# A change to a kernel

A Trainium2 kernel in raw Bass. Each change is traced through the code before it is run; then its result is given, and at the end why.

## The inputs

From the reference program:

~~~python
D_MODEL = 1024
BATCH = 1
SEQ = 256
DEPTH = 1
GRID_W = 64
CTX_LEN = 256
HEAD_DIM = 64
ATTN_HEADS = 8
ATTN_KV_HEADS = 2
GQA_GROUP = ATTN_HEADS // ATTN_KV_HEADS
RET_HEADS = 8
ATTN_WIDTH = ATTN_HEADS * HEAD_DIM
KV_WIDTH = ATTN_KV_HEADS * HEAD_DIM
RET_WIDTH = RET_HEADS * HEAD_DIM
MIX_WIDTH = ATTN_WIDTH + RET_WIDTH
IN_PROJ_WIDTH = ATTN_WIDTH + 2 * KV_WIDTH + 4 * RET_WIDTH
SPLITS = (ATTN_WIDTH, ATTN_WIDTH + KV_WIDTH, ATTN_WIDTH + 2 * KV_WIDTH,
          ATTN_WIDTH + 2 * KV_WIDTH + RET_WIDTH, ATTN_WIDTH + 2 * KV_WIDTH + 2 * RET_WIDTH,
          ATTN_WIDTH + 2 * KV_WIDTH + 3 * RET_WIDTH)
FFN_HIDDEN = -(-8 * D_MODEL // (3 * 256)) * 256
N_MOD = 6
QBLOCK = 128
RET_CHUNK = 128
ROPE_BASE = 10000.0
ATTN_SCALE = HEAD_DIM ** -0.5
EPS = 1e-6
D_MIX = D_MODEL
HGRN_W = D_MIX // 2
CONV_W = D_MIX - HGRN_W
HGRN_HEADS = 4
HGRN_DV = HGRN_W // HGRN_HEADS
HGRN_DK = 128
HGRN_F = HGRN_HEADS * HGRN_DK
CONV_GROUPS = 8
CONV_K = 3
CHUNK = 64
def setup_inputs(seed=0):
    out = dict(first_inputs(seed))
    for name, value in second_inputs(seed + 1).items():
        if name != "x":
            out[name + "_2"] = value
    return out
def setup_inputs(seed=0):
    import zlib
    import numpy as np
    out = dict(_drawn_inputs(seed))
    spreads = {}
    factors = {'g_post_mix': 2.733,
     'g_post_ffn': 2.841,
     'q_norm_g': 8.0,
     'k_norm_g': 8.0,
     'ffn1_norm_2': 5.902,
     'mix_norm_2': 2.919,
     'lb_param_2': 8.0,
     'hgrn_out_norm_2': 8.0,
     'xattn_norm_2': 8.0,
     'mem_norm_2': 8.0,
     'ffn2_norm_2': 24.046,
     'final_norm_2': 8.085}
    for name, (base, spread) in spreads.items():
        noise = np.random.default_rng([zlib.crc32(name.encode()), seed]).standard_normal(out[name].shape)
        drawn = base * np.exp(spread * noise) if base else spread * noise
        out[name] = __import__('jax').numpy.asarray(drawn.astype(out[name].dtype))
    for name, factor in factors.items():
        out[name] = (out[name] * factor).astype(out[name].dtype)
    return out
~~~

## The kernel

This version passes the check below. Parts that the changes do not touch are left out, as marked.

~~~python
from contextlib import ExitStack
import numpy as np
import concourse.bass as bass
from concourse import mybir
F32 = mybir.dt.float32
F32R = mybir.dt.float32r
I32 = mybir.dt.int32
ALU = mybir.AluOpType
ACT = mybir.ActivationFunctionType
AX = mybir.AxisListType
P = 128
T = 256
TB = T // P
D = 1024
KC = D // P
HD = 64
HEADS = 8
KV_HEADS = 2
GROUP = HEADS // KV_HEADS
PAIRS = HEADS // 2
FFN = 2816
UP = FFN // 256
# ... lines 23 to 27 left out
RING = 3
LEVELS = 7
W_KV = 0
W_IN = W_KV + 8
W_OUT = W_IN + 11
W_UP = [W_OUT + 4, 0, 0]
W_DN = [W_UP[0] + 2 * UP, 0, 0]
# ... lines 35 to 43 left out
N_MOD = 24
MOD_A = 8
STREAM = [("w", W_KV)]
# ... lines 47 to 53 stand in the diff
    for _ in range(IN_MODS[_j]):
        STREAM.append(("mod", _m))
        _m += 1
# ... lines 57 to 63 stand in the diff
_at = 0
for _name, _n in [("g_pre_mix", 8), ("g_post_mix", 8), ("g_pre_ffn", 8), ("g_post_ffn", 8), ("b_mod", 48),
# ... lines 66 to 77 left out
def shape_constants():
    i = np.arange(P, dtype=np.float32)
    ident = np.eye(P, dtype=np.float32)
# ... lines 81 to 91 left out
    cos, sin = np.cos(ang), np.sin(ang)
    tiles = lambda a: a.reshape(TB, P, HD).transpose(1, 0, 2).reshape(P, TB * HD)
# ... lines 94 to 96 left out
    src, dst = np.arange(P)[:, None], np.arange(P)[None, :]
# ... lines 98 to 107 left out
class BankPlan:
# ... lines 109 to 112 left out
    def streamed(self, name, bank):
        self.of[name] = (bank, self.fills[bank], None)
        self.fills[bank] += 1
    def signalled(self, name, bank):
        self.of[name] = (bank, self.fills[bank], self.signals[bank])
        self.fills[bank] += 1
        self.signals[bank] += 1
FIRST_T = [(stage, 2 * half + e) for half in range(2) for stage in ("xT", "ctxT") for e in range(2)]
def plan_banks():
    plan = BankPlan()
    def transposes(stage, n):
        for q in range(n):
            plan.signalled((stage, q), 5 + q % 2)
# ... lines 126 to 134 left out
        for tb in range(TB):
# ... lines 136 to 139 left out
        for tb in range(TB):
            plan.streamed(("kv", c, tb), (c % 2) * 2 + tb)
    plan.streamed("mod_a", 7)
    transposes("keyT", 4)
# ... lines 144 to 150 stand in the diff
    plan.signalled("states", 4)
# ... lines 152 to 170 stand in the diff
    for q in range(4):
        plan.signalled(("gain_row", q), 4 + q % 2)
# ... lines 173 to 179 left out
    for part, banks in [("zf", [0, 1]), ("zq", [2, 3]), ("zi", [0, 1]), ("zc", [2, 3]), ("zu", [0, 1]),
                        ("zb", [2, 3]), ("zg", [0, 1])]:
        for tb, bank in enumerate(banks):
# ... lines 183 to 203 left out
        for tb in range(TB):
# ... lines 205 to 207 left out
        for tb in range(TB):
# ... lines 209 to 211 left out
        for tb in range(TB):
            plan.signalled(("mscores", h, tb), [4, 7][tb])
        plan.signalled(("mprobsT", h), 5 + h % 2)
    for half in range(2):
        for tb in range(TB):
# ... lines 217 to 219 left out
        for tb in range(TB):
# ... lines 221 to 224 left out
def two_blocks_kernel(nc, io):
    plan = plan_banks()
# ... lines 227 to 229 left out
    def sem(name):
        if name not in named:
            named[name] = sems.enter_context(nc.semaphore(name))
        return named[name]
    with sems, stack:
# ... lines 235 to 240 left out
        hT_hi = sb("hT_hi", [P, KC, T], F32R)
        hT_lo = sb("hT_lo", [P, KC, T], F32R)
# ... lines 243 to 258 left out
        ident = fixed[:, 0:P]
# ... lines 260 to 275 left out
        arena = sb("arena", [P, ARENA])
# ... lines 277 to 286 left out
        qaT, kaT = carve(0, PAIRS, T), carve(1024, KV_HEADS, 4 * P)
        qrT = carve(2048, PAIRS, T)
        krT = xn[:].rearrange("p b d -> p (b d)").rearrange("p (h t) -> p h t", t=T)
        acc_a = carve(0, 2, 2, 512)
        const1 = carve(at, N_CONST1); at += N_CONST1
        vr = carve(at, 4, 512); ctx_in = carve(at, TB, D); at += 2048
# ... lines 293 to 298 stand in the diff
        qan = carve(at, TB, 512); at += 1024
# ... lines 300 to 305 stand in the diff
        state = shifted_T[:].rearrange("p a (h c) -> p a h c", c=HD)
        ctx_decay = sb("ctx_decay", [P, 4, HEADS])
        lg_rows = sb("lg_rows", [P, 16])
        lg_pairs = sb("lg_pairs", [P, 8])
# ... lines 310 to 315 left out
        def c1(name, a=0, b=None):
            lo, hi = CONST1[name]
            return const1[:, lo + a:(lo + b if b is not None else hi)]
# ... lines 319 to 341 left out
        bank = [stack.enter_context(nc.psum_tensor(f"bank{b}", [P, 512], F32)) for b in range(8)]
# ... lines 343 to 349 left out
        def free(eng, name):
            b, k, _ = plan.of[name]
            if k:
                eng.wait_ge(bank_read[b], k)
            return bank[b]
        def filled(eng, name):
            b, _, s = plan.of[name]
            eng.wait_ge(bank_full[b], s + 1)
            return bank[b]
        def read_out(eng, name):
            b, k, _ = plan.of[name]
            eng.wait_ge(bank_read[b], k + 1)
        def bank_of(name):
            return bank[plan.of[name][0]]
        def full_sem(name):
            return bank_full[plan.of[name][0]]
        def read_sem(name):
            return bank_read[plan.of[name][0]]
# ... lines 368 to 380 left out
        def product_done(eng, name, c):
# ... lines 382 to 386 left out
            unit = W_DN[name[1]] + UP - 1 if name[0] == "down" else last[name[0]] + step[name[0]] * c
# ... lines 388 to 434 left out
        def _(act):
            chained = [0]
            def chain(ins):
                chained[0] += 1
                ins.then_inc(sem("act_chain"), 1)
                act.wait_ge(sem("act_chain"), chained[0])
            def high_part(v_slot, u_slot, loads, used, waits=True):
                act.wait_ge(raw_ready[u_slot], loads)
                if waits:
                    act.wait_ge(split_used, used)
                act.activation(w_hi[:, v_slot, :], raw[:, u_slot, :], ACT.Copy).then_inc(hi_ready, 1)
            split = [0]
            def split_to(n):
                while split[0] < min(n, N_W):
                    v = split[0]
                    u = RAW_AT[("w", v)]
                    high_part(v % RING, u % RING, 16 * (u // RING + 1), v - RING + 1, v >= RING)
                    split[0] += 1
            def split_behind(p):
# ... lines 454 to 460 stand in the diff
                act.wait_ge(split_used, v + 1)
            norms = [0]
            def norm_stats(src, ready):
# ... lines 464 to 468 left out
                act.activation(xn_junk[0], src[:, 0, :], ACT.Square, accum_out=ssq[:, 0:1]).then_inc(sem("norm_ss_a"), 1)
                act.wait_ge(sem("norm_ss_a"), n + 1)
                act.wait_ge(sem("norm_ss_v"), n + 1)
                act.activation(rms[:, :], ssq[:, :], ACT.Sqrt, scale=1.0 / D, bias=eps[:, 0:1]).then_inc(sem("norm_rms"), 1)
                act.wait_ge(sem("norm_rstd"), n + 1)
            xn_junk = [rows[:, 0, :]]
            def norm_scale(src, dst):
                act.activation(dst[:, 0, :], src[:, 0, :], ACT.Copy, scale=rstd[:, 0:1]).then_inc(sem("xn_a"), 1)
            def split_T(stage, gain=None, shifted=False, hi=hT_hi, n=4, qs=None, first=0):
                for q in qs or range(n):
                    if shifted:
                        act.wait_ge(sem("full_T"), shifts[0] + 1)
                        act.activation(hi[:, 2 * q:2 * q + 2, :], shift_buf(shifts[0]), ACT.Copy).then_inc(sem("T_hi"), 1)
# ... lines 482 to 486 left out
                            .then_inc(sem("T_hi"), 1)
# ... lines 488 to 490 left out
                            .then_inc(sem("T_hi"), 1)
            shifts = [0]
            def copy_out(name, dst, func=ACT.Copy, n=512, scale=1.0):
                act.activation(dst, bank_of(name)[:, 0:n], func, scale=scale).then_inc(read_sem(name), 1)
# ... lines 495 to 507 left out
            for c in range(4):
# ... lines 509 to 512 left out
                for tb in range(TB):
                    dst = (mem_k if c < 2 else memV)[:, tb, (c % 2) * 512:(c % 2 + 1) * 512]
# ... lines 515 to 518 left out
                if c == 2:
                    act.wait_ge(sem("lg_neg"), 2)
                    act.wait_ge(sem("const1_loaded"), 16)
                    for fb in range(2):
                        for jb in range(TB):
                            a = act.activation(ctx_decay[:, 2 * fb + jb, :], lg_rows[:, 8 * fb:8 * fb + 8], ACT.Exp,
                                               scale=c1("ctx_dist", 2 * fb + jb, 2 * fb + jb + 1))
                            a.then_inc(sem("ctx_decay"), 1)
            split_to(W_IN + 1)
            for q in range(4):
                b = filled(act, ("keyT", q))
                act.activation(memKT[:, 2 * q:2 * q + 2, :].rearrange("p a t -> p (a t)"), b[:, :], ACT.Copy)\
                    .then_inc(read_sem(("keyT", q)), 1)
            for n in range(4):
# ... lines 533 to 539 stand in the diff
                    for tile in range(4):
                        copy_out((part, tile), staged[:, tile, :])
# ... lines 542 to 544 left out
                elif part == "kava":
                    for tile in range(4):
                        copy_out((part, tile), kava[:, tile, :], n=256)
# ... lines 548 to 567 stand in the diff
                    half = slice(64 * e, 64 * e + 64)
                    ins = act.activation(krT.rearrange("p (n e) t -> p n e t", e=2)[half, 2 * q:2 * q + 2, e, :],
                                         b[half, :].rearrange("p (n t) -> p n t", t=T), ACT.Copy)
                ins.then_inc(read_sem(("krT", q)), 1)
            b = filled(act, ("kaT", 0))
            for e in range(2):
# ... lines 574 to 584 stand in the diff
                    filled(act, ("probsT", s - 2))
                act.activation(probs[:, s % 2, :], bank_of(("scores", s))[:, :], ACT.Exp, scale=HD ** -0.5,
# ... lines 587 to 616 stand in the diff
            act.wait_ge(sem("ret_var"), 1)
            act.activation(head_rms[:, :], head_ss[:, :], ACT.Sqrt, scale=1.0 / HD, bias=eps[:, 0:1])\
                .then_inc(sem("ret_rms"), 1)
            split_to(W_OUT + 4)
            for q in range(4):
                b = filled(act, ("gain_row", q))
                act.activation(rows[:, q // 2, (q % 2) * 512:(q % 2 + 1) * 512], b[:, :], ACT.Copy)\
                    .then_inc(read_sem(("gain_row", q)), 1)
# ... lines 625 to 635 left out
            def ffn(f):
                up, dn = W_UP[f], W_DN[f]
                def silu_gate(c, before):
                    act.wait_ge(split_used, before)
                    for tb in range(TB):
                        act.activation(gate[:, c % 3, tb, :], bank[(c % 3) * 2 + tb][:, 0:256], ACT.Silu,
                                       scale=rstd[:, tb:tb + 1] if f else 1.0)\
# ... lines 643 to 781 left out
        def _(dve):
            chained = [0]
            def chain(ins):
                chained[0] += 1
                ins.then_inc(sem("dve_chain"), 1)
                dve.wait_ge(sem("dve_chain"), chained[0])
# ... lines 788 to 800 left out
            hi_seen = [0]
# ... lines 802 to 819 left out
                    dve.wait_ge(sem("T_hi"), hi_seen[0])
# ... lines 821 to 829 left out
            def split_T(stage, gain=None, shift=None, hi=hT_hi, lo=hT_lo, n=4, first=0):
# ... lines 831 to 833 left out
                for q in range(n):
                    name = (stage, q)
                    hi_seen[0] += 1
                    dve.wait_ge(sem("T_hi"), hi_seen[0])
                    b = bank_of(name)
                    if gain is None:
                        k = slice(first + 2 * q, first + 2 * q + 2)
                        dve.tensor_tensor(lo[:, k, :], b[:, :].rearrange("p (a t) -> p a t", t=T),
                                          hi[:, k, :].bitcast(F32), ALU.subtract).then_inc(read_sem(name), 1)
                    else:
                        for e in range(2):
                            k = 2 * q + e
                            ins = dve.scalar_tensor_tensor(out=lo[:, k, :], in0=b[:, e * T:(e + 1) * T],
                                                           scalar=gain[:, k:k + 1], in1=hi[:, k, :].bitcast(F32),
                                                           op0=ALU.mult, op1=ALU.subtract)
                        ins.then_inc(read_sem(name), 1)
            ropes = [0]
            def rope(src, cos, sin, dst, n):
                v = src.rearrange("p (h d) -> p h d", d=HD)
                a = rope_a[:, 0:n * HD].rearrange("p (h d) -> p h d", d=HD)
                b = rope_b[:, 0:n * HD].rearrange("p (h d) -> p h d", d=HD)
                dve.tensor_tensor(a, v, over_heads(cos, n, HD), ALU.mult)
                dve.tensor_tensor(b[:, :, 0:HD // 2], v[:, :, HD // 2:HD], over_heads(sin[:, 0:HD // 2], n, HD // 2), ALU.mult)
                chain(dve.tensor_tensor(b[:, :, HD // 2:HD], v[:, :, 0:HD // 2], over_heads(sin[:, HD // 2:HD], n, HD // 2),
                                        ALU.mult))
                if len(dst.shape) == 4:
                    a = a.rearrange("p (k j) d -> p k j d", k=KV_HEADS)
                    b = b.rearrange("p (k j) d -> p k j d", k=KV_HEADS)
                dve.tensor_tensor(dst, a, b, ALU.add).then_inc(sem("rope_done"), 1)
                ropes[0] += 1
                dve.wait_ge(sem("rope_done"), ropes[0])
            heads = lambda ap: ap.rearrange("p (h d) -> p h d", d=HD)
# ... lines 866 to 873 left out
            dve.tensor_scalar(lg_pairs[:, :], lg_pairs[:, :], -1.0, None, ALU.mult).then_inc(sem("lg_neg"), 1)
            def weigh_mod(m):
                u, c, half = RAW_AT[("mod", m)], m // 2, m % 2
                dve.wait_ge(raw_ready[u % RING], 16 * (u // RING + 1))
                if half == 0 and (2 <= c < MOD_A // 2 or c >= MOD_A // 2 + 2):
                    if c - 2 in MOD_STEPS:
                        filled(dve, ("mod_col", c - 2))
                    else:
                        dve.wait_ge(sem("mod_col"), c - 1)
                for k in range(4):
                    w = raw[:, u % RING, k * 512:(k + 1) * 512]
                    for cond in range(2 if m < MOD_A else 1):
                        acc = acc_a[:, c % 2, cond, :] if m < MOD_A else acc_b[:, c % 2, :]
                        s = silu_c[:, 4 * half + k, cond:cond + 1]
                        if half == 0 and k == 0:
                            ins = dve.tensor_scalar(acc, w, s, None, ALU.mult)
                        else:
                            ins = dve.scalar_tensor_tensor(out=acc, in0=w, scalar=s, in1=acc, op0=ALU.mult, op1=ALU.add)
                    if k < 3:
                        chain(ins)
                ins.then_inc(mod_used, 1)
                dve.wait_ge(mod_used, m + 1)
# ... lines 896 to 923 left out
            dve.tensor_tensor(a_mix[:], a_mix[:], heads_bc(col("g_pre_mix"), 8, 2), ALU.mult).then_inc(read_sem("mod_a"), 1)
# ... lines 925 to 940 left out
            for fb in range(2):
                for jb in range(TB):
# ... lines 943 to 949 stand in the diff
            chain(dve.tensor_tensor(sq, kava[:, :, 0:P], kava[:, :, 0:P], ALU.mult))
            dve.reduce_sum(head_ss[:, 0:8], rope_a.rearrange("p (h d) -> p h d", d=HD), AX.X).then_inc(sem("ka_ss"), 1)
# ... lines 952 to 957 left out
            for tile in range(2):
                dve.tensor_tensor(heads(ka_all[:, tile, :]), heads(kava[:, 2 + tile, 0:P]),
# ... lines 960 to 966 stand in the diff
                ins = dve.memset(kaT[other, e, :], 0.0)
            ins.then_inc(sem("keys_padded"), 1)
# ... lines 969 to 977 left out
            for tb in range(TB):
                ins = dve.tensor_tensor(heads(staged[:, tb, :]), heads(staged[:, tb, :]),
                                        heads_bc(head_rstd[:, tb * 8:tb * 8 + 8], HEADS, HD), ALU.mult)
            chain(ins)
# ... lines 982 to 991 stand in the diff
                ins = dve.tensor_copy(state.rearrange("p a (n e) c -> p a n e c", e=2)[half, :, :, e, :],
                                      b[half, :].rearrange("p (a n c) -> p a n c", a=2, c=HD))
            ins.then_inc(read_sem("states"), 1)
            def decay_of(r):
                if r:
                    dve.wait_ge(sem("decay_mat"), r)
                chain(dve.tensor_scalar(decay_arg, c1("fwd_dist"), lg_rows[:, r:r + 1], None, ALU.mult))
                dve.scalar_tensor_tensor(out=decay_arg, in0=c1("bwd_dist"), scalar=lg_rows[:, 8 + r:9 + r], in1=decay_arg,
                                         op0=ALU.mult, op1=ALU.add).then_inc(sem("decay_arg"), 1)
            def negative_max(s, name, n, scale):
                b = filled(dve, name)
                chain(dve.reduce_max(row_max[:, s:s + 1], b[:, 0:n], AX.X))
                dve.tensor_scalar(row_max[:, s:s + 1], row_max[:, s:s + 1], -scale, None, ALU.mult).then_inc(sem("neg_max"), 1)
# ... lines 1005 to 1009 left out
            def mod_column(cs, name):
                b = bank_of(name)
                ins = dve.tensor_tensor(mod[:, 4 * cs[0]:4 * cs[-1] + 4, 0], b[:, 0:4 * len(cs)],
                                        col("b_mod", 4 * cs[0], 4 * cs[-1] + 4), ALU.add)
                ins.then_inc(read_sem(name), 1)
# ... lines 1015 to 1054 stand in the diff
                dve.tensor_tensor(gain_diag[g].rearrange("p (k t) -> p k t", t=P), over_heads(ident, KC, P),
# ... lines 1056 to 1067 stand in the diff
                chain(dve.reduce_sum(row_max[:, tb * 8:tb * 8 + 8], heads(b[:, :]), AX.X))
                chain(dve.tensor_scalar(row_max[:, tb * 8:tb * 8 + 8], row_max[:, tb * 8:tb * 8 + 8], -1.0 / HD, None, ALU.mult))
# ... lines 1070 to 1078 left out
            for tb in range(TB):
                v = xn[:, tb, 512:1024]
                chain(dve.tensor_tensor(heads(v), heads(v), heads_bc(head_rstd[:, tb * 8:tb * 8 + 8], HEADS, HD), ALU.mult))
                dve.tensor_tensor(v, v, silu_gr[:, tb, :], ALU.mult).then_inc(read_sem(("ret", tb)), 1)
            split_T("mixT", n=2, first=4)
            def post_norm(y, name, g):
                for c in range(2):
                    product_done(dve, name, c)
                    dve.tensor_copy(y[:, 1, c * 512:(c + 1) * 512], bank_of((*name, 1, c))[:, :])\
                        .then_inc(read_sem((*name, 1, c)), 1)
# ... lines 1089 to 1263 left out
        def _(pe):
# ... lines 1265 to 1268 left out
            def unit(v, ready, tiles, ks, n, first, last, slot=None):
                pe.wait_ge(split_ready, ready)
                s = v % RING
                for hi, lo, tb, out in tiles:
                    for e, k in enumerate(ks):
                        t = slice(tb * P, (tb + 1) * P)
                        w = slice(e * n, (e + 1) * n)
                        ins = three(out[:, 0:n], hi[:, k, t], lo[:, k, t], w_hi[:, s, w], w_lo[:, s, w],
                                    first and e == 0, last and e == len(ks) - 1)
                ins.then_inc(split_used, 1)
            def project(v, names, tiles=None, halves=(0, 1), ready=None):
                tiles = tiles or [(hT_hi, hT_lo, 0), (hT_hi, hT_lo, 1)]
                for n, half in enumerate(halves):
                    if ready:
                        ready(half)
                    if n == 0:
                        outs = [free(pe, name) for name in names]
# ... lines 1286 to 1302 left out
            def transposes(stage, src, n=4, qs=None):
                for q in qs or range(n):
                    b = free(pe, (stage, q))
                    for e in range(2):
                        for tb in range(TB):
                            ins = pe.transpose(b[:, e * T + tb * P:e * T + (tb + 1) * P],
                                               src[:, tb, (2 * q + e) * P:(2 * q + e + 1) * P], ident)
                    ins.then_inc(full_sem((stage, q)), 1)
# ... lines 1311 to 1320 left out
            def mod_columns_b(c):
                pe.wait_ge(mod_used, 2 * c + 2)
                if c in MOD_STEPS:
                    free(pe, ("mod_col", c))
                    mod_columns(("mod_col", c), c, [acc_b[:, c % 2, :]]).then_inc(full_sem(("mod_col", c)), 1)
                else:
                    mod_columns("mod_b", c, [acc_b[:, c % 2, :]], 4 * (c - 4)).then_inc(sem("mod_col"), 1)
# ... lines 1328 to 1340 left out
            def first_transposes(names):
                for stage, q in names:
# ... lines 1343 to 1346 left out
                                               (xn if stage == "xT" else rows)[:, tb, (2 * q + e) * P:(2 * q + e + 1) * P], ident)
                    ins.then_inc(full_sem((stage, q)), 1)
# ... lines 1349 to 1356 stand in the diff
                            for q in range(2):
                                read_out(pe, (stage, 2 * j + q))
                    if e == 0:
                        outs = [free(pe, (part, t)) for t in range(len(tiles))]
                    if j == 2:
                        free(pe, "mod_b")
                    if 3 <= j < 8:
                        mod_columns_b(MOD_A // 2 + j - 3)
# ... lines 1365 to 1371 stand in the diff
            for fb in range(2):
                for h in range(HEADS):
                    o = b[64 * (h % 2):64 * (h % 2) + 64, fb * 256 + (h // 2) * HD:fb * 256 + (h // 2 + 1) * HD]
                    for jb in range(TB):
# ... lines 1376 to 1390 stand in the diff
            def scores(s):
                h, tb = s // 2, s % 2
                j, kv = h % GROUP, h // GROUP
                b = free(pe, ("scores", s))
                pe.matmul(b[:, :], qaT[:, j, tb * P:(tb + 1) * P], kaT[:, kv, :],
                          start=True, stop=True).then_inc(full_sem(("scores", s)), 1)
# ... lines 1397 to 1406 left out
            def retained(r):
                read_out(pe, ("ret_scores", r))
                pe.wait_ge(sem("q_decayed"), 2 * (r // 2) + 2)
                read_out(pe, "states")
                for ib in range(TB):
                    o = free(pe, ("ret", ib))[:, r * HD:(r + 1) * HD]
                    for jb in range(TB):
                        pe.matmul(o, ret_p[:, r % 2, jb * T + ib * P:jb * T + (ib + 1) * P], vr[:, jb, r * HD:(r + 1) * HD],
                                  start=(jb == 0), stop=False)
                    for fb in range(2):
# ... lines 1417 to 1455 stand in the diff
                b = free(pe, ("gain_row", q))
                pe.matmul(b[:, :], ones, gain_diag[q // 2][:, (q % 2) * 512:(q % 2 + 1) * 512], start=True, stop=True)\
                    .then_inc(full_sem(("gain_row", q)), 1)
            for q in range(2):
                read_out(pe, ("ret", q))
            for q in range(2):
                b = free(pe, ("mixT", q))
                for e in range(2):
                    for tb in range(TB):
                        k = 4 + 2 * q + e
                        ins = pe.transpose(b[:, e * T + tb * P:e * T + (tb + 1) * P], xn[:, tb, k * P:(k + 1) * P], ident)
# ... lines 1467 to 1473 stand in the diff
                    for half in range(2):
                        if inputs:
# ... lines 1476 to 1680 left out
    kr, vr, qa, qr, gr = (cut(w_in, at) for at in (1280, 1792, 0, 768, 2304))
# ... lines 1682 to 1693 left out
    units = {"w": w, "mod": mods}
# ... lines 1695 to 1707 left out
    tiles = lambda v: v[0].reshape(TB, P, D).transpose(1, 0, 2)
# ... lines 1709 to 1730 left out
~~~

## The check

Each version is built for the chip and then run in the instruction-level simulator with its race detector on. The run must end, and the outputs must be finite and agree with the reference within bounds. A version can fail by a data race, a semaphore race, a deadlock, NaN or inf, wrong values, a read of memory that it has not written, or a refusal by the build. The simulator fills memory that was never written with NaN and refuses most reads of bytes that still belong to an earlier tile.

## Change 1, to the kernel above

~~~diff
--- before.py
+++ after.py
@@ -47,7 +47,7 @@
 for _v in range(W_KV + 1, W_IN):
     STREAM += [("w", _v), ("mod", _v - W_KV - 1)]
 STREAM.append(("mod", MOD_A - 1))
-IN_MODS = [0, 2, 2, 2, 2, 2, 1, 1, 0, 0, 0]
+IN_MODS = [0, 2, 2, 2, 2, 2, 2, 0, 0, 0, 0]
 _m = MOD_A
 for _j in range(11):
     STREAM.append(("w", W_IN + _j))
@@ -57,7 +57,9 @@
 STREAM += [("mod", m) for m in range(_m, N_MOD)]
 STREAM += [("w", v) for v in range(W_OUT, N_W)]
 MODS_IN = (MOD_A + sum(IN_MODS)) // 2
-MOD_STEPS = {MODS_IN + n: 2 + 2 * n for n in range(N_MOD // 2 - MODS_IN)}
+MOD_STEPS = {MODS_IN + n: 8 + 4 * n for n in range(N_MOD // 2 - MODS_IN)}
+UNIT_STEPS = {1: 7, 4: 8, 7: 9, 10: 10}
+QR_STEP, GR_STEP = 5, 11
 HEAD_UNITS = W_OUT + N_MOD
 RAW_AT = {unit: u for u, unit in enumerate(STREAM)}
 COLS = {}
@@ -144,7 +146,7 @@
     for n, name in enumerate(FIRST_T):
         plan.signalled(name, 4 + n % 4)
     for part, banks in [("kr", [0, 1, 2, 3]), ("vr", [4, 5, 6, 0]), ("kava", [1, 2, 3, 4]),
-                        ("qa", [5, 6]), ("qr", [0, 1]), ("gr", [2, 3])]:
+                        ("qa", [5, 6])]:
         for tile, bank in enumerate(banks):
             plan.streamed((part, tile), bank)
     plan.streamed("mod_b", 7)
@@ -152,19 +154,23 @@
     transposes("krT", 2)
     transposes("kaT", 1)
     transposes("qaT", 2)
-    transposes("qrT", 2)
     for s in range(2 * HEADS):
         plan.signalled(("scores", s), s % 2)
-        if s % 2 == 0:
-            plan.signalled(("ret_scores", s // 2), 3)
+        if UNIT_STEPS.get(s) in (7, 9):
+            for tb in range(TB):
+                plan.streamed(("qr" if UNIT_STEPS[s] == 7 else "gr", tb), 6 + tb)
         plan.signalled(("probsT", s), 2)
         for c, step in MOD_STEPS.items():
             if step == s:
                 plan.signalled(("mod_col", c), 3)
+    for q in range(2):
+        plan.signalled(("qrT", q), 3)
     plan.streamed(("att", 0), 4)
     plan.streamed(("att", 1), 5)
     plan.streamed(("ret", 0), 6)
     plan.streamed(("ret", 1), 7)
+    for r in range(HEADS):
+        plan.signalled(("ret_scores", r), 4 + r % 2)
     for c in range(2):
         for tb in range(TB):
             plan.streamed(("mix_out", tb, c), tb * 2 + c)
@@ -293,6 +299,7 @@
         kava = carve(at, 4, 256); at += 1024
         staged = carve(at, 4, 512); mem_in = carve(at, TB, D)
         decay_arg, decay_mat = carve(at, 384), carve(at + 384, 384)
+        decay_mats = [decay_mat]
         q_dec = carve(at + 768, 2, T); q_decayed = carve(at + 1280, 2, T); at += 2048
         krn = carve(at, TB, 512); y_mix = carve(at, TB, D); at += 1024
         qrn = carve(at, TB, 512); at += 1024
@@ -300,6 +307,7 @@
         gain_diag = [krn.rearrange("p a n -> p (a n)"), qan.rearrange("p a n -> p (a n)")]
         k_fb = carve(at, 2, TB, 512); mem_k = carve(at, TB, D)
         ret_p, probs = carve(at, 2, 2 * T), carve(at + 1024, 2, 512); at += 2048
+        decay_mats.append(probs[:, 0, 0:384])
         rope_a, rope_b = carve(at, 512), carve(at + 512, 512); probsT = carve(at, 2, 4 * P); at += 1024
         silu_gr = carve(at, TB, 512); tables = carve(at, 4, TB * HD); at += 1024
         ka_all = carve(at, 4, P); at += 512
@@ -454,7 +462,7 @@
                 passed = RAW_AT[("w", p + 1)]
                 reach = lambda v: all(STREAM[u][0] == "w" or u < passed for u in range(RAW_AT[("w", v)] - RING + 1))
                 n = p + 1
-                while n < min(p + 1 + RING, W_OUT) and reach(n):
+                while n < min(p + 1 + RING, W_IN + 8) and reach(n):
                     n += 1
                 split_to(n)
             def used(v):
@@ -533,7 +541,7 @@
                 if n == 2:
                     split_to(W_IN + 2)
                 split_T(None, shifted=True, hi=[hT_hi, hcT_hi][n % 2], qs=[2 * (n // 2), 2 * (n // 2) + 1])
-            for part, v, n in [("kr", 0, 2), ("vr", 2, 2), ("kava", 4, 1), ("qa", 5, 2), ("qr", 7, 2), ("gr", 9, 2)]:
+            for part, v, n in [("kr", 0, 2), ("vr", 2, 2), ("kava", 4, 1), ("qa", 5, 2)]:
                 split_behind(W_IN + v + n - 1)
                 used(W_IN + v + n - 1)
                 if part == "kr":
@@ -548,20 +556,13 @@
                     act.wait_ge(sem("ka_ss"), 1)
                     act.activation(head_rms[:, 0:8], head_ss[:, 0:8], ACT.Sqrt, scale=1.0 / HD, bias=eps[:, 0:1])\
                         .then_inc(sem("ka_rms"), 1)
-                elif part == "qa":
+                else:
                     act.wait_ge(sem("kr_done"), 1)
                     for tb in range(TB):
                         copy_out((part, tb), staged[:, tb, :])
                     act.wait_ge(sem("qa_ss"), 1)
                     act.activation(head_rms[:, :], head_ss[:, :], ACT.Sqrt, scale=1.0 / HD, bias=eps[:, 0:1])\
                         .then_inc(sem("qa_rms"), 1)
-                elif part == "qr":
-                    for tb in range(TB):
-                        copy_out((part, tb), staged[:, 2 + tb, :])
-                else:
-                    act.wait_ge(sem("rope_done"), 6)
-                    for tb in range(TB):
-                        copy_out((part, tb), silu_gr[:, tb, :], ACT.Silu)
             for q in range(2):
                 b = filled(act, ("krT", q))
                 for e in range(2):
@@ -574,11 +575,12 @@
                 half = slice(64 * e, 64 * e + 64)
                 ins = act.activation(kaT[half, e, :], b[half, :], ACT.Copy)
             ins.then_inc(read_sem(("kaT", 0)), 1)
-            for name, dst in [("qaT", qaT), ("qrT", qrT)]:
+            def queries_out(name, dst):
                 for q in range(2):
                     b = filled(act, (name, q))
                     act.activation(dst[:, 2 * q:2 * q + 2, :].rearrange("p a t -> p (a t)"), b[:, :], ACT.Copy)\
                         .then_inc(read_sem((name, q)), 1)
+            queries_out("qaT", qaT)
             def attention_probs(s):
                 act.wait_ge(sem("neg_max"), s + 1)
                 if s >= 2:
@@ -587,30 +589,47 @@
                                bias=row_max[:, s:s + 1], accum_out=row_sum[:, s:s + 1]).then_inc(read_sem(("scores", s)), 1)
             attention_probs(0)
             for s in range(2 * HEADS):
-                r = s // 2
                 if s + 1 < 2 * HEADS:
                     attention_probs(s + 1)
-                if s == 2 * HEADS - 3:
-                    split_to(W_OUT + RING)
-                if s % 2 == 0:
-                    act.wait_ge(sem("decay_arg"), r + 1)
-                    if r:
-                        read_out(act, ("ret_scores", r - 1))
-                    act.activation(decay_mat, decay_arg, ACT.Exp).then_inc(sem("decay_mat"), 1)
-                    if r % 2 == 0:
-                        if r:
-                            act.wait_ge(sem("q_decayed"), r)
-                        act.activation(q_dec[:, 0, :], c1("from_start"), ACT.Exp, scale=lg_pairs[:, r // 2:r // 2 + 1])
-                        act.activation(q_dec[:, 1, :], c1("to_end"), ACT.Exp, scale=lg_pairs[:, 4 + r // 2:5 + r // 2])\
-                            .then_inc(sem("q_dec"), 1)
                 b = filled(act, ("probsT", s))
                 if s >= 2:
                     act.wait_ge(sem("att_step"), s - 1)
                 act.activation(probsT[:, s % 2, :], b[:, :], ACT.Copy).then_inc(read_sem(("probsT", s)), 1)
+                if s - 1 in UNIT_STEPS:
+                    split_to(min(W_IN + UNIT_STEPS[s - 1] + 1 + RING, W_OUT))
+                if s == QR_STEP:
+                    used(W_IN + 8)
+                    for tb in range(TB):
+                        copy_out(("qr", tb), staged[:, 2 + tb, :])
+                if s == GR_STEP:
+                    act.wait_ge(sem("rope_done"), 6)
+                    used(W_IN + 10)
+                    for tb in range(TB):
+                        copy_out(("gr", tb), silu_gr[:, tb, :], ACT.Silu)
+                if s == 2 * HEADS - 3:
+                    split_to(W_OUT + RING)
+            queries_out("qrT", qrT)
+            def decays(r):
+                act.wait_ge(sem("decay_arg"), r + 1)
+                if r >= 2:
+                    read_out(act, ("ret_scores", r - 2))
+                act.activation(decay_mats[r % 2], decay_arg, ACT.Exp).then_inc(sem("decay_mat"), 1)
+            def query_decays(r):
+                if r:
+                    act.wait_ge(sem("q_decayed"), r)
+                act.activation(q_dec[:, 0, :], c1("from_start"), ACT.Exp, scale=lg_pairs[:, r // 2:r // 2 + 1])
+                act.activation(q_dec[:, 1, :], c1("to_end"), ACT.Exp, scale=lg_pairs[:, 4 + r // 2:5 + r // 2])\
+                    .then_inc(sem("q_dec"), 1)
+            decays(0)
+            query_decays(0)
             act.wait_ge(sem("att_step"), 2 * HEADS)
             for tb in range(TB):
                 act.activation(hT_hi[:, 0:4, tb * P:(tb + 1) * P], bank_of(("att", tb))[:, :].rearrange("p (a t) -> p a t", t=P),
                                ACT.Copy).then_inc(sem("T_hi"), 1)
+            for r in range(1, HEADS):
+                decays(r)
+                if r % 2 == 0:
+                    query_decays(r)
             for tb in range(TB):
                 act.wait_ge(sem("ret_centred"), tb + 1)
                 act.activation(probs[:, tb, :], xn[:, tb, 512:1024], ACT.Square).then_inc(sem("ret_sq"), 1)
@@ -943,7 +962,7 @@
                     ins = dve.tensor_tensor(heads(k_fb[:, fb, jb, :]), heads(staged[:, 2 + jb, :]),
                                             heads_bc(ctx_decay[:, 2 * fb + jb, :], HEADS, HD), ALU.mult)
             ins.then_inc(sem("kr_done"), 1)
-            for m in range(MOD_A + 4, MOD_A + 10):
+            for m in range(MOD_A + 4, MOD_A + 8):
                 weigh_mod(m)
             read_out(dve, ("kava", 3))
             sq = rope_a.rearrange("p (a b) -> p a b", b=P)
@@ -960,7 +979,7 @@
                                   over_heads(col("qk_gain", HD, 2 * HD), KV_HEADS, HD), ALU.mult)
                 rope(kava[:, tile, 0:P], tables[:, 2, tile * HD:(tile + 1) * HD], tables[:, 3, tile * HD:(tile + 1) * HD],
                      heads(ka_all[:, 2 + tile, :]), KV_HEADS)
-            for m in range(MOD_A + 10, 2 * MODS_IN):
+            for m in range(MOD_A + 8, MOD_A + 10):
                 weigh_mod(m)
             for e in range(2):
                 other = slice(64 * (1 - e), 64 * (1 - e) + 64)
@@ -982,10 +1001,8 @@
             for tb in range(TB):
                 rope(staged[:, tb, :], tables[:, 0, tb * HD:(tb + 1) * HD], tables[:, 1, tb * HD:(tb + 1) * HD],
                      qan[:, tb, :].rearrange("p (j k d) -> p k j d", k=KV_HEADS, d=HD), HEADS)
-            read_out(dve, ("qr", 1))
-            for tb in range(TB):
-                rope(staged[:, 2 + tb, :], c1("rope_cos", tb * HD, (tb + 1) * HD), c1("rope_sin", tb * HD, (tb + 1) * HD),
-                     heads(qrn[:, tb, :]), HEADS)
+            for m in range(MOD_A + 10, 2 * MODS_IN):
+                weigh_mod(m)
             b = filled(dve, "states")
             for e in range(2):
                 half = slice(64 * e, 64 * e + 64)
@@ -1015,40 +1032,54 @@
                 read_out(dve, name)
             dve.wait_ge(sem("mod_col"), MODS_IN)
             mod_column(list(range(MOD_A // 2, MODS_IN)), "mod_b")
-            decay_of(0)
+            def retention_queries():
+                read_out(dve, ("qr", 1))
+                for tb in range(TB):
+                    rope(staged[:, 2 + tb, :], c1("rope_cos", tb * HD, (tb + 1) * HD), c1("rope_sin", tb * HD, (tb + 1) * HD),
+                         heads(qrn[:, tb, :]), HEADS)
             negative_max(0, ("scores", 0), 512, HD ** -0.5)
             for s in range(2 * HEADS):
-                r = s // 2
                 if s + 1 < 2 * HEADS:
                     negative_max(s + 1, ("scores", s + 1), 512, HD ** -0.5)
                 normalise(s)
-                if s % 2 == 0:
-                    dve.wait_ge(sem("decay_mat"), r + 1)
-                    chain(dve.tensor_tensor(decay_mat[:, P:2 * P], decay_mat[:, P:2 * P], ident, ALU.add))
-                    b = filled(dve, ("ret_scores", r))
-                    if r >= 2:
-                        dve.wait_ge(sem("ret_step"), r - 1)
-                    for jb in range(TB):
-                        ins = dve.scalar_tensor_tensor(out=ret_p[:, r % 2, jb * T:(jb + 1) * T], in0=b[:, jb * T:(jb + 1) * T],
-                                                       scalar=HD ** -0.5, in1=decay_mat[:, (1 - jb) * P:(3 - jb) * P],
-                                                       op0=ALU.mult, op1=ALU.mult)
-                    ins.then_inc(read_sem(("ret_scores", r)), 1)
-                    if r % 2 == 0:
-                        dve.wait_ge(sem("q_dec"), r // 2 + 1)
-                        read_out(dve, ("qrT", 1))
-                        if r:
-                            dve.wait_ge(sem("ret_step"), r)
-                        for fb in range(2):
-                            dve.tensor_tensor(q_decayed[:, fb, :], qrT[:, r // 2, :], q_dec[:, fb, :], ALU.mult)\
-                                .then_inc(sem("q_decayed"), 1)
-                    if r < HEADS - 1:
-                        decay_of(r + 1)
                 for c, step in MOD_STEPS.items():
                     if s in (step - 2, step - 1):
                         weigh_mod(2 * c + s - step + 2)
                     elif step == s:
                         filled(dve, ("mod_col", c))
                         mod_column([c], ("mod_col", c))
+                if s == QR_STEP + 4:
+                    retention_queries()
+                if s == 2 * HEADS - 2:
+                    decay_of(0)
+            for tb in range(TB):
+                hi_seen[0] += 1
+                dve.wait_ge(sem("T_hi"), hi_seen[0])
+                t = slice(tb * P, (tb + 1) * P)
+                dve.tensor_tensor(hT_lo[:, 0:4, t], bank_of(("att", tb))[:, :].rearrange("p (a t) -> p a t", t=P),
+                                  hT_hi[:, 0:4, t].bitcast(F32), ALU.subtract).then_inc(read_sem(("att", tb)), 1)
+            for r in range(HEADS):
+                if r % 2 == 0:
+                    dve.wait_ge(sem("q_dec"), r // 2 + 1)
+                    read_out(dve, ("qrT", 1))
+                    if r:
+                        dve.wait_ge(sem("ret_step"), r)
+                    for fb in range(2):
+                        dve.tensor_tensor(q_decayed[:, fb, :], qrT[:, r // 2, :], q_dec[:, fb, :], ALU.mult)\
+                            .then_inc(sem("q_decayed"), 1)
+                dve.wait_ge(sem("decay_mat"), r + 1)
+                m = decay_mats[r % 2]
+                chain(dve.tensor_tensor(m[:, P:2 * P], m[:, P:2 * P], ident, ALU.add))
+                b = filled(dve, ("ret_scores", r))
+                if r >= 2:
+                    dve.wait_ge(sem("ret_step"), r - 1)
+                for jb in range(TB):
+                    ins = dve.scalar_tensor_tensor(out=ret_p[:, r % 2, jb * T:(jb + 1) * T], in0=b[:, jb * T:(jb + 1) * T],
+                                                   scalar=HD ** -0.5, in1=m[:, (1 - jb) * P:(3 - jb) * P],
+                                                   op0=ALU.mult, op1=ALU.mult)
+                ins.then_inc(read_sem(("ret_scores", r)), 1)
+                if r < HEADS - 1:
+                    decay_of(r + 1)
             dve.tensor_tensor(gain_col[:, 0, :], mod[:, 16:24, 0], col("g_post_mix"), ALU.mult)
             chain(dve.tensor_tensor(gain_col[:, 1, :], mod[:, 40:48, 0], col("g_post_ffn"), ALU.mult))
             for g in range(2):
@@ -1056,12 +1087,6 @@
                                   heads_bc(gain_col[:, g, :], KC, P), ALU.mult).then_inc(sem("gain_diag"), 1)
             chain(dve.tensor_scalar(a_ffn[:, :], mod[:, 32:40, 0], 1.0, None, ALU.add))
             chain(dve.tensor_tensor(a_ffn[:, :], a_ffn[:, :], col("g_pre_ffn"), ALU.mult))
-            for tb in range(TB):
-                hi_seen[0] += 1
-                dve.wait_ge(sem("T_hi"), hi_seen[0])
-                t = slice(tb * P, (tb + 1) * P)
-                dve.tensor_tensor(hT_lo[:, 0:4, t], bank_of(("att", tb))[:, :].rearrange("p (a t) -> p a t", t=P),
-                                  hT_hi[:, 0:4, t].bitcast(F32), ALU.subtract).then_inc(read_sem(("att", tb)), 1)
             dve.wait_ge(sem("ret_step"), HEADS)
             for tb in range(TB):
                 b = bank_of(("ret", tb))
@@ -1349,8 +1374,7 @@
             first_transposes(FIRST_T)
             both = [(hT_hi, hT_lo, 0), (hT_hi, hT_lo, 1), (hcT_hi, hcT_lo, 0), (hcT_hi, hcT_lo, 1)]
             j = 0
-            for part, units, tiles in [("kr", 2, both), ("vr", 2, both), ("kava", 1, both), ("qa", 2, both[:2]),
-                                       ("qr", 2, both[:2]), ("gr", 2, both[:2])]:
+            for part, units, tiles in [("kr", 2, both), ("vr", 2, both), ("kava", 1, both), ("qa", 2, both[:2])]:
                 for e in range(units):
                     if j < 2:
                         for stage in ("xT", "ctxT"):
@@ -1365,7 +1389,8 @@
                     ks, n = (range(4 * e, 4 * e + 4), 512) if units == 2 else (range(8), 256)
                     unit(W_IN + j, W_IN + j + 1, [(*t, o) for t, o in zip(tiles, outs)], ks, n, e == 0, e == units - 1)
                     j += 1
-            mod_columns_b(MODS_IN - 1)
+            for c in range(MOD_A // 2 + 4, MODS_IN):
+                mod_columns_b(c)
             pe.wait_ge(sem("kr_done"), 1)
             read_out(pe, ("vr", 3))
             b = free(pe, "states")
@@ -1376,15 +1401,14 @@
                         ins = pe.matmul(o, k_fb[:, fb, jb, h * HD:(h + 1) * HD], vr[:, 2 + jb, h * HD:(h + 1) * HD],
                                         start=(jb == 0), stop=(jb == 1))
             ins.then_inc(full_sem("states"), 1)
-            pe.wait_ge(sem("rope_done"), 8)
+            pe.wait_ge(sem("rope_done"), 6)
             transposes("krT", krn, 2)
             b = free(pe, ("kaT", 0))
             for tile in range(4):
                 ins = pe.transpose(b[:, tile * P:(tile + 1) * P], ka_all[:, tile, :], ident)
             ins.then_inc(full_sem(("kaT", 0)), 1)
             transposes("qaT", qan, 2)
-            transposes("qrT", qrn, 2)
-            for name, n in (("krT", 2), ("kaT", 1), ("qaT", 2), ("qrT", 2)):
+            for name, n in (("krT", 2), ("kaT", 1), ("qaT", 2)):
                 for q in range(n):
                     read_out(pe, (name, q))
             pe.wait_ge(sem("keys_padded"), 1)
@@ -1417,39 +1441,53 @@
                         ins = pe.matmul(o, q_decayed[:, fb, ib * P:(ib + 1) * P], state[:, fb, r, :],
                                         start=False, stop=(fb == 1))
                 ins.then_inc(sem("ret_step"), 1)
+            def input_unit(j):
+                part, e = ("qr", "gr")[(j - 7) // 2], (j - 7) % 2
+                outs = [(free(pe, (part, tb)) if e == 0 else bank_of((part, tb))) for tb in range(TB)]
+                unit(W_IN + j, W_IN + j + 1, [(hT_hi, hT_lo, tb, outs[tb]) for tb in range(TB)], range(4 * e, 4 * e + 4), 512,
+                     e == 0, e == 1)
             scores(0)
             for s in range(2 * HEADS):
                 if s + 1 < 2 * HEADS:
                     scores(s + 1)
-                if s % 2 == 0:
-                    r = s // 2
-                    b = free(pe, ("ret_scores", r))
-                    for jb in range(TB):
-                        ins = pe.matmul(b[:, jb * T:(jb + 1) * T], krT[:, r, jb * P:(jb + 1) * P], qrT[:, r // 2, :],
-                                        start=True, stop=True)
-                    ins.then_inc(full_sem(("ret_scores", r)), 1)
                 if s:
                     weighted(s - 1)
+                if s in UNIT_STEPS:
+                    input_unit(UNIT_STEPS[s])
                 pe.wait_ge(sem("probs_ready"), s + 1)
                 b = free(pe, ("probsT", s))
                 for kb in range(4):
                     ins = pe.transpose(b[:, kb * P:(kb + 1) * P], probs[:, s % 2, kb * P:(kb + 1) * P], ident)
                 ins.then_inc(full_sem(("probsT", s)), 1)
-                if s % 2 == 1:
-                    retained(s // 2)
                 for c, step in MOD_STEPS.items():
                     if step == s:
                         mod_columns_b(c)
+                if s == 2 * HEADS - 2:
+                    pe.wait_ge(sem("rope_done"), 8)
+                    for q in range(2):
+                        transposes("qrT", qrn, qs=[q])
             weighted(2 * HEADS - 1)
-            read_out(pe, ("att", 0))
-            read_out(pe, ("att", 1))
-            def mix_out(half):
-                for c in range(2):
-                    v = W_OUT + 2 * half + c
-                    outs = [(free(pe, ("mix_out", tb, c)) if half == 0 else bank_of(("mix_out", tb, c))) for tb in range(TB)]
-                    unit(v, v + 1, [(hT_hi, hT_lo, tb, outs[tb]) for tb in range(TB)], range(4 * half, 4 * half + 4), 512,
-                         half == 0, half == 1)
-            mix_out(0)
+            def retention_scores(r):
+                b = free(pe, ("ret_scores", r))
+                for jb in range(TB):
+                    ins = pe.matmul(b[:, jb * T:(jb + 1) * T], krT[:, r, jb * P:(jb + 1) * P], qrT[:, r // 2, :],
+                                    start=True, stop=True)
+                ins.then_inc(full_sem(("ret_scores", r)), 1)
+            def mix_out(half, c):
+                v = W_OUT + 2 * half + c
+                outs = [(free(pe, ("mix_out", tb, c)) if half == 0 else bank_of(("mix_out", tb, c))) for tb in range(TB)]
+                unit(v, v + 1, [(hT_hi, hT_lo, tb, outs[tb]) for tb in range(TB)], range(4 * half, 4 * half + 4), 512,
+                     half == 0, half == 1)
+            for q in range(2):
+                read_out(pe, ("qrT", q))
+            retention_scores(0)
+            for r in range(HEADS):
+                if r + 1 < HEADS:
+                    retention_scores(r + 1)
+                if r == 4:
+                    mix_out(0, 0)
+                retained(r)
+            mix_out(0, 1)
             for q in range(4):
                 if q % 2 == 0:
                     pe.wait_ge(sem("gain_diag"), q // 2 + 1)
@@ -1467,7 +1505,8 @@
                 ins.then_inc(full_sem(("mixT", q)), 1)
             for q in range(2):
                 read_out(pe, ("mixT", q))
-            mix_out(1)
+            for c in range(2):
+                mix_out(1, c)
             def ffn(f, stage):
                 up, dn = W_UP[f], W_DN[f]
                 def up_chunk(c, ready, frees, inputs=None):
~~~

### Trace

1. Hunks in order.
- `IN_MODS` is reshuffled. `MOD_STEPS` moves to later steps, and `UNIT_STEPS`, `QR_STEP = 5`, `GR_STEP = 11` are new.
- Bank plan: qr/gr go to banks 6 and 7 inside the score loop, `mod_col` and both `qrT` to bank 3, and `ret_scores` to banks 4 and 5 after att.
- `decay_mats` gains a second buffer at `probs[:, 0, 0:384]`.
- ACT: the `split_behind` limit is W_IN+8. The qr/gr copies move into the loop, `queries_out("qrT", qrT)` follows it, and the decays follow that.
- DVE: `weigh_mod` ranges are re-cut and the qr rope moves to s = 9. `decay_of(0)` is at s = 14, and att lows and retention come after the loop.
- PE: four parts are projected up front. `input_unit` runs in the loop, the qrT transposes at s = 14, and retention with `mix_out` after it.

2. Constants. The new `IN_MODS` sums to 6*2 = 12, as the old list did (5*2+1+1). `MODS_IN` = (8+12)/2 = 10, so `MOD_STEPS` = {10: 8, 11: 12}. Mods 8..19 follow w1..w6; then come w7..w10, mods 20..23 and the W_OUT units.

3. Does the re-cut weighing leave a mod out or starve PE? DVE weighs 12..15, then 16 and 17 after the kava ropes, then 18 and 19 after the qa ropes. PE runs columns c = 4..7 at j = 3..6, then 8 and 9. Column 7 needs `mod_used` 16, which mods 14 and 15 give before kava is needed. Mod 16 (c = 8) waits for `mod_col` 7, given by c = 6 at j = 5. Mod 18 waits for 8, given by c = 7 at j = 6. No cycle appears here.

4. Can ACT block on a raw slot in `split_behind`? At qa, p = W_IN+6 and passed = RAW_AT[w7]. `reach(W_IN + 7)` covers units up to w6, so w7 is split. Its place in the stream is behind mods 18 and 19, whose slots need 16 and 17 used. DVE weighs those after `ka_rms`, which ACT has already given. The `split_used` wait is for W_IN+5, met by the kava unit. It closes, as far as the printed lines show the loader's order.

5. Units in the loop. PE s = 1 runs w7 into banks 6 and 7. Bank 7 needs the `mod_b` read, done by DVE before its loop; bank 6 needs the qaT 1 read, which PE already awaited. ACT at s = 2 does `split_to(min(W_IN + 11, W_OUT))`. w10 needs `split_used` W_IN+8, which is w7 at s = 1. PE s = 4 runs w8, and ACT s = 5 copies qr. PE s = 7 runs w9 once the qr reads are in; s = 10 runs w10, and ACT s = 11 copies gr. The trips fit.

6. Staging memory. `decay_arg` and `decay_mat` lie on staged columns 0..767, `q_dec` on 768..1279 and `q_decayed` on 1280..1791. The qr copy fills 1024..2047 at ACT s = 5. The DVE rope reads it at s = 9 (`if s == QR_STEP + 4`), and `rope_done` 8 precedes the qrT transposes. `decay_of(0)` is at DVE s = 14, after the rope. The overlap is ordered.

7. Is `probs[:, 0, 0:384]` free when `decays(1)` writes it? Its last attention tile is s = 14. ACT has passed `filled(act, ("probsT", 14))`, so the transposes have read it. A later Square into it waits for `ret_centred`, behind DVE's last use. This closes.

8. hT writes. ACT overwrites `hT_hi[:, 0:4]` only after `att_step` 16. That increment comes from `weighted(15)`, issued after the last input unit at s = 10. The Trainium skill's tensor engine page states that matmuls start and complete in program order. The gr unit has therefore finished reading.

9. Bank 3. The plan says `for q in range(2): plan.signalled(("qrT", q), 3)`. Let K be the fills of bank 3 before qrT 0, the last of them `mod_col` 11, read by DVE at s = 12. `signalled` stores `self.fills[bank]` and adds one, so qrT 0 has k = K and qrT 1 has k = K+1. `free` does `eng.wait_ge(bank_read[b], k)`.

10. Who provides read number K+1? On PE, s = 14 is `2 * HEADS - 2`. After probsT 14 the queue waits `rope_done` 8, met at DVE s = 9. It then runs `transposes("qrT", qrn, qs=[q])` for q = 0 and 1. For q = 0, `qs or range(n)` is [0], and `free` at K passes. For q = 1, `free` waits for `bank_read[3]` >= K+1, which is the read of qrT 0.

11. That read is made only by ACT's `queries_out("qrT", qrT)`, which increments `read_sem((name, q))`. The call stands at the indentation of `for s in range(2 * HEADS):`, so it runs after the whole loop. Could ACT leave the loop first? At s = 15 it executes `b = filled(act, ("probsT", s))`, a wait for the signal of probsT 15. PE issues that signal in its own trip s = 15, behind the blocked wait of trip 14.

12. Could another reader raise `bank_read[3]`? DVE does `read_out(dve, ("qrT", 1))`, a wait and not an increment. Its `mod_column` calls add one each for c = 10 and 11, already within K. At s = 15 DVE can finish `normalise(15)`, then stops on `T_hi`, which needs ACT after `att_step` 16. `scores(15)` was issued earlier in trip 14, so nothing there helps. The cycle is PE (qrT 1) on ACT (qrT 0 read), and ACT (probsT 15) on PE trip 15. In the former code qrT alternated between banks 5 and 6, ahead of the loop.

13. Remaining places. `ret_scores` 0 and 1 in banks 4 and 5 wait for the att reads, which DVE gives before its retention loop. ret_scores r and r+1 alternate banks, so that one-ahead issue has room. `mix_out(0, 0)` at r = 4 reads hT parts whose lows precede the att reads. The placement of `acc_b` is left out and is not judged.

14. Weighing. No earlier fault was found, and the wait cycle of steps 9 to 12 holds on every schedule, since each link is a queue-order wait. The forecast is a hang at score step 14 on the tensor queue.

Verdict before the run: it deadlocks (chance of passing: 3 in 100).

### Result

The version failed with a data race.

~~~text
RaceCondition: Single-core race (core 0)
WRITE(arena) without proper synchronization with prior op READ(arena) which is PE instruction #856, but this WRITE is only synchronized with PE instructions through #855.
Prior Instruction I-3783 :  PE Matmult wait:S[bank4_read]>=5 out=[dt.float32@bank4_set+32768:[[512, 64], [1, 128]]] in=[dt.float32@arena_set+15876:[[18440, 128], [1, 128]], dt.float32@arena_set+8388:[[18440, 128], [1, 64]]] start_tensor_calc=True stop_tensor_calc=False tile_size=(128, 64) tile_position=(0, 64) 
Current Instruction I-1915 : DVE TensorTensor wait:S[bank7_read]>=5 out=[dt.float32@arena_set+15876:[[18440, 128], [1, 512]]] in=[dt.float32@arena_set+9732:[[18440, 128], [1, 512]], dt.float32@arena_set+5380:[[18440, 128], [0, 8], [1, 64]]] op=AluOpType.mult 
  Fi
~~~

## Trying a fix

The write is DVE's first `rope` product, into `rope_a` at arena+15876, input `staged[:, 2]` at +9732. `probsT[:, 0, :]` has the same columns. The read, PE #856, is `weighted(8)`'s first matmul: bank 4 is att 0, and partition 64 and value operand +8388 mark the second KV head. Its `bank4_read` wait is PE's; `bank7_read` >= 5 is DVE's wait for ("qr", 1), and orders only through #855. The message's tail is cut. The change moved this rope from before the loop to s = 9, where both `probsT` slots are live. It needs scratch no other engine uses: `staged` rows 0 and 1 are idle between the qa ropes and `decay_of(0)`; the decays used them before. Separately, the wait cycle of steps 9 to 12 remains; ACT must read `qrT` in trip 14.

~~~diff
--- before.py
+++ after.py
@@ -609,5 +609,6 @@
                 if s == 2 * HEADS - 3:
                     split_to(W_OUT + RING)
-            queries_out("qrT", qrT)
+                if s == 2 * HEADS - 2:
+                    queries_out("qrT", qrT)
             def decays(r):
                 act.wait_ge(sem("decay_arg"), r + 1)
@@ -868,8 +869,8 @@
                         ins.then_inc(read_sem(name), 1)
             ropes = [0]
-            def rope(src, cos, sin, dst, n):
+            def rope(src, cos, sin, dst, n, tmp_a=rope_a, tmp_b=rope_b):
                 v = src.rearrange("p (h d) -> p h d", d=HD)
-                a = rope_a[:, 0:n * HD].rearrange("p (h d) -> p h d", d=HD)
-                b = rope_b[:, 0:n * HD].rearrange("p (h d) -> p h d", d=HD)
+                a = tmp_a[:, 0:n * HD].rearrange("p (h d) -> p h d", d=HD)
+                b = tmp_b[:, 0:n * HD].rearrange("p (h d) -> p h d", d=HD)
                 dve.tensor_tensor(a, v, over_heads(cos, n, HD), ALU.mult)
                 dve.tensor_tensor(b[:, :, 0:HD // 2], v[:, :, HD // 2:HD], over_heads(sin[:, 0:HD // 2], n, HD // 2), ALU.mult)
@@ -1037,5 +1038,5 @@
                 for tb in range(TB):
                     rope(staged[:, 2 + tb, :], c1("rope_cos", tb * HD, (tb + 1) * HD), c1("rope_sin", tb * HD, (tb + 1) * HD),
-                         heads(qrn[:, tb, :]), HEADS)
+                         heads(qrn[:, tb, :]), HEADS, staged[:, 0, :], staged[:, 1, :])
             negative_max(0, ("scores", 0), 512, HD ** -0.5)
             for s in range(2 * HEADS):
~~~

The rope products now leave `probsT` alone, and DVE's own waits on `rope_done` in `rope`, passed on to ACT by `decay_arg`, keep the later decay writes behind them. ACT reads qrT 0 after probsT 14, so PE can transpose qrT 1 and reach trip 15. No space or bank count changes. The risk is a left-out user of `staged` rows 0 and 1, or a later race in the new retention phase that the first message hid. Chance of passing: 80 in 100.

The patched version passed the check.

The run confirms that with separate scratch and the earlier `qrT` read no race or hang is left in the simulator; the patched version was not run on a chip. The patch cures the overlap. Its two parts, the earlier `qrT` read and the separate rope scratch, were not tried apart, so the cycle rests on the code alone. The wait for ("qr", 1) is not what orders DVE through #855: ACT makes that read in its trip 5. DVE's wait for `scores(10)` in its trip 9 does, since PE issues `scores(10)` just before `weighted(8)`. PE's trip 15 now waits for ACT's read of qrT 0 in trip 14; issuing the transposes after `weighted(2 * HEADS - 1)`, with `queries_out("qrT", qrT)` left after ACT's loop, would also break the cycle.

## Why change 1 failed

A read by one engine and a write by another on the same bytes need semaphore waits that put one after the other, directly or through other ordered instructions. The rule comes from the message; the Trainium skill's architecture page also calls unsynchronised access a real hazard. Before the change every rope preceded DVE's score loop, and no `probsT` copy could start before `normalise(0)` had supplied probabilities. A chip could be harmed: rope products can replace probabilities still to be read, or ACT's copies can overwrite the rope scratch.

The trace in hindsight. Step 6 stopped short: what it says of the staged columns holds, but it closed with "The overlap is ordered" without listing what the rope writes on the way. The carve line printed as context in the diff puts `probsT` on `rope_a` and `rope_b`.

Step 14's "No earlier fault was found" therefore missed one: s = 9 comes before s = 14. The cycle of steps 9 to 12 does follow from the printed code, but no run reached it: the race stopped the failing version first, and the patched version removes both.

To carry over. When a call to a helper is moved into a loop, list the helper's scratch buffers as well as its source and result, and look in the carve lines for other names on those bytes that the loop keeps live.
